# A change to a kernel

A Trainium2 kernel in raw Bass. Each change is traced through the code before it is run; then its result is given, and at the end why.

## The inputs

From the reference program:

~~~python
D_MODEL = 2048
BATCH = 1
SEQ = 256
DEPTH = 2
FFN_HIDDEN = ((8 * D_MODEL + 3 * 256 - 1) // (3 * 256)) * 256
SC_WIDTH = D_MODEL // 2
SC_KERNEL = 3
DN_HEADS = 8
DN_HEAD_DIM = 128
DN_WIDTH = DN_HEADS * DN_HEAD_DIM
DN_CONV = 4
DN_CHUNK = 64
HY_WIDTHS = [SC_WIDTH, SC_WIDTH, SC_WIDTH, 3 * DN_WIDTH, DN_WIDTH, DN_HEADS, DN_HEADS]
HY_COLS = sum(HY_WIDTHS)
NSA_HEADS = 16
NSA_KV_HEADS = 4
NSA_HEAD_DIM = 128
NSA_KV_WIDTH = NSA_KV_HEADS * NSA_HEAD_DIM
CMP_BLOCK = 32
CMP_STRIDE = 16
CMP_HIDDEN = 2 * NSA_HEAD_DIM
SEL_BLOCK = 64
N_SELECT = 16
WINDOW = 512
SEL_Q_BLOCK = 16
WIN_Q_BLOCK = 128
NSA_WIDTHS = [NSA_HEADS * NSA_HEAD_DIM] + [NSA_KV_WIDTH] * 6 + [3 * NSA_HEADS]
NSA_COLS = sum(NSA_WIDTHS)
ATTN_SCALE = NSA_HEAD_DIM ** -0.5
ROPE_THETA = 10000.0
LN_EPS = 1e-5
NORM_EPS = 1e-6
NEG_INF = -1e30
DEEPNORM_ALPHA = (2 * DEPTH) ** 0.25
DEEPNORM_BETA = (8 * DEPTH) ** -0.25
N_EVEN = (DEPTH + 1) // 2
N_ODD = DEPTH // 2
~~~

The reference program's inputs, by name, type and shape:

~~~text
x: float32 [1, 256, 2048]
positions: int32 [1, 256]
ln_mix_g: float32 [2, 2048]
ln_mix_b: float32 [2, 2048]
ln_ffn_g: float32 [2, 2048]
ln_ffn_b: float32 [2, 2048]
ffn_w_in: float32 [2, 2048, 11264]
ffn_w_out: float32 [2, 5632, 2048]
hy_w_in: float32 [1, 2048, 7184]
sc_conv_w: float32 [1, 3, 1024]
dn_conv_w: float32 [1, 4, 3072]
dn_a_log: float32 [1, 8]
dn_dt_bias: float32 [1, 8]
dn_norm_w: float32 [1, 128]
hy_w_out: float32 [1, 2048, 2048]
nsa_w_in: float32 [1, 2048, 5168]
cmp_pos_k: float32 [1, 32, 128]
cmp_w1_k: float32 [1, 4096, 256]
cmp_w2_k: float32 [1, 256, 128]
cmp_pos_v: float32 [1, 32, 128]
cmp_w1_v: float32 [1, 4096, 256]
cmp_w2_v: float32 [1, 256, 128]
nsa_w_out: float32 [1, 2048, 2048]
~~~

## The kernel

This version passes the check below. Parts that the changes do not touch are left out, as marked.

~~~python
from contextlib import ExitStack
import numpy as np
import concourse.bass as bass
from concourse import mybir
F32 = mybir.dt.float32
F32R = mybir.dt.float32r
I32 = mybir.dt.int32
ALU = mybir.AluOpType
ACT = mybir.ActivationFunctionType
AX = mybir.AxisListType
ds = bass.ds
P = 128
D = 2048
KT = D // P
SEQ = 256
NT = SEQ // P
DEPTH = 2
FFN = ((8 * D + 3 * 256 - 1) // (3 * 256)) * 256
FT = FFN // P
CH = 512
# ... lines 21 to 23 left out
NH, NG = 16, 4
# ... lines 25 to 27 left out
NCMP = SEQ // STRIDE - CMPB // STRIDE + 1
# ... lines 29 to 43 left out
def at(c, i=None, per=0):
    return c if i is None else i * per + c
class Plan:
    def __init__(self):
        self.slab, self.chunk = {}, {}
# ... lines 49 to 57 left out
def trunk(nc, x_in, positions, ln_mix_g, ln_mix_b, ln_ffn_g, ln_ffn_b, ffn_w_in, ffn_w_out,
# ... lines 59 to 62 left out
    S, C = plan.slab, plan.chunk
    ctx = ExitStack()
    with ctx:
        def sem(name):
            return ctx.enter_context(nc.semaphore(name))
# ... lines 68 to 82 left out
        a_hi = sb("a_hi", [P, 4, SEQ], F32R)
        a_lo = sb("a_lo", [P, 4, SEQ], F32R)
# ... lines 85 to 89 left out
        ident = sb("ident", [P, P])
# ... lines 91 to 106 left out
        used = 0
# ... lines 108 to 142 left out
        hT = big[:, 0:FT * SEQ].rearrange("p (f t) -> p f t", f=FT)
        yt_flat = yt[:, :, :].rearrange("p a t -> p (a t)")
        sg = yt_flat[:, 0:1024].rearrange("p (t n) -> p t n", t=NT)
        hid = yt_flat[:, 1024:2048].rearrange("p (t n) -> p t n", t=NT)
        used = 0
# ... lines 148 to 186 left out
        bank = [ctx.enter_context(nc.psum_tensor(f"bank{n}", [P, 512], F32)) for n in range(8)]
        def pair(c):
            return bank[2 * (c % 2)], bank[2 * (c % 2) + 1]
        slab_in = [sem(f"slab_in{n}") for n in range(RAW_SLOTS)]
        first_in = [sem(f"first_in{n}") for n in range(RAW_SLOTS)]
        w_hi_ready, w_lo_ready = sem("w_hi_ready"), sem("w_lo_ready")
        half_used = sem("half_used")
        a_hi_ready, a_lo_ready = sem("a_hi_ready"), sem("a_lo_ready")
        pair_free = [sem(f"pair_free{n}") for n in range(2)]
        sp_ready = [sem(f"sp_ready{n}") for n in range(4)]
        sp_free = [sem(f"sp_free{n}") for n in range(4)]
        x_in_sem, xt_in, small_in, nsa_in, w2_in = sem("x_in_sem"), [sem(f"xt_in{q}") for q in range(8)], sem("small_in"), sem("nsa_in"), sem("w2_in")
        gb_in, out_done = sem("gb_in"), sem("out_done")
        consts, pool_chain, x_scaled = sem("consts"), sem("pool_chain"), sem("x_scaled")
        dve, act_done = sem("dve"), sem("act_done")
# ... lines 202 to 208 stand in the diff
        base_in_ready = sem("base_in_ready")
        for_act, for_pe, from_act, gb_free = sem("for_act"), sem("for_pe"), sem("from_act"), sem("gb_free")
        block = ctx.enter_context(nc.Block())
        def pair(c):
            return bank[2 * (c % 2)], bank[2 * (c % 2) + 1]
        K, n_uses = {}, 0
        def uses(names):
            nonlocal n_uses
            for name in names:
                K[name] = n_uses
                n_uses += 1
        uses([("ba",)])
        uses([("norm", u) for u in range(8)])
        uses([("gc",)])
        uses([("ktok", hh) for hh in range(2)] + [("vtok", t, hh) for t in range(NT) for hh in range(2)])
        for t, hh in units:
            uses([("row", t, hh), ("beta", t, hh), ("kk", t, hh), ("kq", t, hh)])
        for n in range(len(BLOCKS)):
            for t, hh in units:
                uses([("g", t, n, hh)] + [("xT", t, hh)] * (n == 0))
            uses([("x", t, n, hh) for t, hh in units])
            if n < len(BLOCKS) - 1:
                uses([("tT", t, n, hh) for t, hh in units])
        uses([("v", 0, hh) for hh in range(2)] + [("s", hh) for hh in range(2)])
        for hh in range(2):
# ... lines 234 to 240 stand in the diff
            uses([("c", g, t)] + [("s", g, t, b, k) for b in range(2) for k in range(t + 1)])
        def probs_use(g, t):
            uses([("cT", g, t)] + [("pT", g, t, b, k) for b in range(2) for k in range(t + 1)])
        def outputs_use(g, t):
            uses([("co", g, t)] + [("po", g, t, b) for b in range(2)])
        uses([("q", a) for a in range(2)])
        scores_use(0, 0)
        for g in range(NG):
            scores_use(g, 1)
            if g:
                uses([("oT", g - 1, 1)])
            probs_use(g, 0)
            outputs_use(g, 0)
            uses([("oT", g, 0)])
            probs_use(g, 1)
            if g < NG - 1:
                uses([("q", 2 * g + 2 + a) for a in range(2)])
# ... lines 258 to 264 stand in the diff
            return bank[4 + K[name] % 4]
        def wait_sp(eng, name, i=None, per=0):
            eng.wait_ge(sp_ready[K[name] % 4], at(K[name] // 4 + 1, i, per // 4))
        HEAD = ("ffn0", "vs", "ffn1", "fout1")
        OUTER = (("out0", KT), ("fout0", FT), ("out1", KT), ("fout1", FT))
        TAIL = 3
        EARLY = {"out0": KT // 2, "out1": KT - HPG}
        def acc_bank(n, t, c):
            return pair(C[HEAD[n]] + t)[c] if c < 2 else bank[4 + 2 * t + c - 2]
        def turned_bank(n, t, q):
            return acc_bank(n, 1, q) if t else acc_bank(n, 0, (2, 3, 1, 2)[q])
# ... lines 276 to 279 left out
        def weights_of(h):
            where, p = spared.get(h, (0, 4))
            if p // 4 in (0, 2):
                return spare_hi[where][:, p % 4, :], spare_lo[where][:, p % 4, :]
            return w_hi[:, h % HL_SLOTS, :], w_lo[:, h % HL_SLOTS, :]
        def slot_before(h):
# ... lines 286 to 291 stand in the diff
            return slice(4 * q, 4 * q + 4), slice(t * P, (t + 1) * P)
        def turn_no(n, t, q):
            return 8 * n + 4 * t + q + 1
        def wait_sp_read(eng, name):
            eng.wait_ge(sp_free[K[name] % 4], K[name] // 4 + 1)
        chunk_end = {}
# ... lines 298 to 331 left out
        def _(sp):
            def slab(s, src, view, i=None, per=0):
                if s >= RAW_SLOTS:
                    sp.wait_ge(w_lo_ready, at(2 * (s - RAW_SLOTS) + 2, i, 2 * per))
                sp.dma_start(view(raw[:, s % RAW_SLOTS, :]), src).then_inc(slab_in[s % RAW_SLOTS], 16)
# ... lines 337 to 340 left out
            def small(name, w):
                lo = w.shape[-1] - P
                slab(S[name], w[:, lo:lo + P].rearrange("(k p) n -> p k n", p=P),
                     lambda v: v.rearrange("p (k n) -> p k n", k=KT))
            def chunk(s, w, col, i=None, per=0):
                for quad in range(4):
                    slab(s + quad, cols(w, quad, col), as_in, i, per)
            def outer(name, w, n):
                with sp.Fori(0, n // 4) as i:
                    for j in range(4):
                        slab(S[name] + j, w[ds(i * 512 + j * P, P), :], lambda v: v, i, 4)
            def ffn(name, layer):
# ... lines 353 to 360 left out
            for p in range(8):
                quad, hf = divmod(p, 2)
                v = slice(2 * p, 2 * p + 2)
                sp.dma_start(yt[:, v, :], x_by_feature[:, v, :]).then_inc(xt_in[p], 16)
                sp.dma_start(as_in(raw[:, quad, :])[:, 2 * hf:2 * hf + 2, :], cols(w, quad, slice(3 * SC, 3 * SC + CH))[:, 2 * hf:2 * hf + 2, :])\
                  .then_inc((slab_in if hf else first_in)[quad], 16)
# ... lines 367 to 405 left out
            for t, col, by, n in pieces:
                sp.wait_ge(by, n)
                sp.dma_start(out[0, t * P:(t + 1) * P, col], x[:, t, col]).then_inc(out_done, 16)
# ... lines 409 to 488 left out
        A0 = {"out0": 0, "fout0": KT, "out1": KT + FT, "fout1": 2 * KT + FT}
# ... lines 490 to 494 left out
        def _(act):
            h_next = [0]
            def halves(count, i=None, per=0):
                for _ in range(count):
                    h = h_next[0]
                    if h >= 2 * total_slabs:
                        return
                    if h < 2 * RAW_SLOTS:
                        act.wait_ge((slab_in if h % 2 else first_in)[h // 2], 16)
                    elif h % 2 == 0:
                        act.wait_ge(slab_in[h // 2 % RAW_SLOTS], at(16 * (h // 2 // RAW_SLOTS + 1), i, 2 * per))
                    if slot_before(h) is not None:
                        act.wait_ge(half_used, at(slot_before(h) + 1, i, per))
                    act.activation(weights_of(h)[0], half_of(h), ACT.Copy).then_inc(w_hi_ready, 1)
                    h_next[0] += 1
            def loop_over(n, per_halves, body):
                with act.Fori(0, n) as i:
                    body(i)
                h_next[0] += (n - 1) * per_halves
            def chunk_in(c, i=None, per=0):
                act.wait_ge(half_used, at(chunk_end[c], i, 16 * per))
                return pair(c)
            def early_split(name, kt):
                act.wait_ge(half_used, 2 * S[name])
                if name == "out1":
                    for t in range(NT):
                        wait_sp_read(act, ("oT", kt // HPG, t))
                act.activation(xt_hi[:, kt, :], outer_src(name)[:, kt, :], ACT.Copy).then_inc(a_hi_ready, 1)
            def late_halves(name, n):
                for kt in range(EARLY[name]):
                    if kt < n - EARLY[name]:
                        early_split(name, EARLY[name] + kt)
# ... lines 527 to 550 stand in the diff
                act.activation(rstd[:, t:t + 1], mv[:, t, 1:2], ACT.Sqrt, bias=eps_ln[:, :]).then_inc(std_ready, 1)
            def normalise(n, t):
                act.wait_ge(nmr_ready, NT * n + t + 1)
                for c in range(2):
                    v = x[:, t, c * D // 2:(c + 1) * D // 2]
                    act.activation(v, v, ACT.Identity, bias=nmr[:, t:t + 1], scale=rstd[:, t:t + 1]).then_inc(x_normed, 1)
            def turned_y(n, t, q):
                tok = feature(t, q)[1]
                act.wait_ge(xT_ready, turn_no(n, t, q))
                src = turned_bank(n, t, q)
                for a in range(4):
                    kt = 4 * q + a
                    ins = act.activation(yt[:, kt, tok], src[:, a * P:(a + 1) * P], ACT.Identity,
                                         bias=lnT[:, 1, kt:kt + 1], scale=lnT[:, 0, kt:kt + 1])
                ins.then_inc(yt_by_act, 1)
            def turned_hi(n, t, q):
                kts, tok = feature(t, q)
# ... lines 568 to 571 left out
                act.activation(xt_hi[:, kts, tok], yt[:, kts, tok], ACT.Copy).then_inc(xt_hi_ready, 1)
            def ln(n):
# ... lines 574 to 589 left out
                halves(2)
                turned_y(n, 1, 1)
                turned_hi(n, 1, 0)
                turned_hi(n, 1, 1)
                halves(1)
                turned_y(n, 1, 3)
# ... lines 596 to 617 stand in the diff
                def body(i):
# ... lines 619 to 633 stand in the diff
                act.wait_ge(xt_in[p], 16)
                act.activation(xt_hi[:, 2 * p:2 * p + 2, :], yt[:, 2 * p:2 * p + 2, :], ACT.Copy).then_inc(xt_hi_ready, 1)
                halves(1)
            def qkv_turn(k, i=None):
                for j in range(2):
                    halves(LEAD if k + j == 0 else 8, i, 16)
                    c = C["qkv"] + 2 * k + j
                    b = chunk_in(c, i, 1)
                    act.wait_ge(stage_free, at(2 * k + j + 1, i, 2))
                    for n in range(2):
                        ins = act.activation(conv_in[:, j, 2 * n:2 * n + 2, :],
                                             b[n][:, :].rearrange("p (f t) -> p f t", f=2), ACT.Copy)
                    ins.then_inc(pair_free[c % 2], 1)
            qkv_turn(0)
            loop_over(2, 16, lambda i: qkv_turn(1, i))
            halves(2)
            act.activation(ba_out, chunk_in(C["ba"])[0][:, 0:SEQ], ACT.Copy).then_inc(pair_free[C["ba"] % 2], 1)
# ... lines 651 to 657 left out
            def norm(u):
                wait_sp(act, ("norm", u))
                if u:
                    act.wait_ge(for_act, u)
                act.activation(norm_q, sp_bank(("norm", u))[:, :].rearrange("p (h d) -> p h d", h=4),
                               ACT.Sqrt, bias=eps_nm[:, :]).then_inc(sp_free[K[("norm", u)] % 4], 1)
            act.wait_ge(consts, 3)
            soft, expA = sm[:, 9, :], misc_w[:, 120:128]
            for j in range(2):
                for n in range(3):
                    m = 3 * j + n
                    if m == 0:
                        halves(8)
                        wait_sp(act, ("ba",))
                        act.activation(sm[:, 0:NT, :], last_cols(("ba",), 2 * DNH), ACT.Copy).then_inc(sp_free[K[("ba",)] % 4], 1)
# ... lines 673 to 689 left out
                    if n == 0:
# ... lines 691 to 696 left out
                        ins.then_inc(pair_free[c % 2], 1)
# ... lines 698 to 704 left out
            def put(name, dst, n=512):
                wait_sp(act, name)
                act.activation(dst, sp_bank(name)[:, 0:n].rearrange("p (h d) -> p h d", h=4), ACT.Copy)\
                   .then_inc(sp_free[K[name] % 4], 1)
# ... lines 709 to 714 left out
            def z_out(j):
# ... lines 716 to 719 left out
                ins.then_inc(pair_free[c % 2], 1)
# ... lines 721 to 791 left out
            def keep_values(n, c):
# ... lines 793 to 795 left out
                ins.then_inc(pair_free[c % 2], 1)
            halves(3)
            keep_values(0, C["vs"])
            for n, kv in enumerate(("kc", "vc")):
                if n:
                    halves(2)
                    c = C["gates"]
                    act.activation(gates_out, chunk_in(c)[0][:, 0:SEQ], ACT.Copy).then_inc(pair_free[c % 2], 1)
                halves(8)
                if n:
                    wait_sp(act, ("gates",))
                    act.activation(gates, last_cols(("gates",), 3 * NH), ACT.Sigmoid).then_inc(sp_free[K[("gates",)] % 4], 1)
# ... lines 808 to 811 left out
                ins.then_inc(pair_free[c % 2], 1)
                if n == 0:
                    rotary_tables()
            def put_hT(name):
                wait_sp(act, name)
                act.activation(cmp_hT[:, :, 0:NCG], sp_bank(name)[:, 0:128].rearrange("p (k n) -> p k n", k=2)[:, :, 0:NCG],
                               ACT.Copy).then_inc(sp_free[K[name] % 4], 1)
            for b in range(2):
# ... lines 820 to 827 left out
                act.activation(cmp_h[0:NCG], sums, ACT.Gelu_apprx_tanh).then_inc(pair_free[c % 2], 1)
            def rope_stage(c, n_for):
# ... lines 830 to 833 left out
                ins.then_inc(pair_free[c % 2], 1)
# ... lines 835 to 842 left out
            act.activation(vcmp[0:NCMP], sp_bank(name)[0:NCMP, :].rearrange("p (g d) -> p g d", g=NG), ACT.Copy)\
               .then_inc(sp_free[K[name] % 4], 1)
# ... lines 845 to 862 left out
            def probs_T(g, t):
                name = ("cT", g, t)
                wait_sp(act, name)
                act.activation(pT_cmp[0:NCMP], sp_bank(name)[0:NCMP, :], ACT.Copy).then_inc(sp_free[K[name] % 4], 1)
                for b in range(2):
                    for k in range(t + 1):
                        name = ("pT", g, t, b, k)
                        wait_sp(act, name)
                        act.activation(pT_buf[b][:, k, :], sp_bank(name)[:, :], ACT.Copy).then_inc(sp_free[K[name] % 4], 1)
# ... lines 872 to 914 left out
        def _(dv):
            h_next = [0]
            n_own, n_pe, n_act = [0], [0], [0]
            def own(ins, i=None, per=0):
                n_own[0] += 1
                ins.then_inc(dve, 1)
                dv.wait_ge(dve, at(n_own[0], i, per))
# ... lines 922 to 932 left out
            def halves(count, i=None, per=0):
                for _ in range(count):
                    h = h_next[0]
                    if h >= 2 * total_slabs:
                        return
                    hi, lo = weights_of(h)
                    dv.wait_ge(w_hi_ready, at(h + 1, i, per))
                    dv.tensor_tensor(lo, half_of(h), hi.bitcast(F32), ALU.subtract).then_inc(w_lo_ready, 1)
                    h_next[0] += 1
            def loop_over(n, per_halves, body, per_own=0):
                o = n_own[0]
                with dv.Fori(0, n) as i:
                    body(i)
                assert n_own[0] == o + per_own
                n_own[0] += (n - 1) * per_own
                h_next[0] += (n - 1) * per_halves
            def chunk_in(c, i=None, per=0):
                dv.wait_ge(half_used, at(chunk_end[c], i, 16 * per))
                return pair(c)
            def chunk_staged(c, i=None, per=0):
                dv.wait_ge(pair_free[c % 2], at(c // 2 + 1, i, per))
# ... lines 954 to 957 left out
            def early_split(name, kt):
                dv.wait_ge(a_hi_ready, A0[name] + kt + 1)
                dv.tensor_tensor(xt_lo[:, kt, :], outer_src(name)[:, kt, :], xt_hi[:, kt, :].bitcast(F32), ALU.subtract)\
                  .then_inc(a_lo_ready, 1)
            def late_halves(name, n):
                for kt in range(EARLY[name]):
                    if kt < n - EARLY[name]:
                        early_split(name, EARLY[name] + kt)
# ... lines 966 to 972 stand in the diff
                    col = kt if i is None else ds(i * 4 + kt, 1)
# ... lines 974 to 990 stand in the diff
                    dv.wait_ge(bank_whole, 7 * n + 4 * t + c + 1)
                else:
                    dv.wait_ge(half_used, 2 * (S[("out0", "fout0", "out1", "fout1")[n]] + (FT if n % 2 else KT)))
                v = x[:, t, c * CH:(c + 1) * CH]
                own(dv.scalar_tensor_tensor(v, v, ALPHA, acc_bank(n, t, c)[:, :], ALU.mult, ALU.add))
                ins = dv.bn_stats(stats[:, t, c, :], v)
# ... lines 997 to 1006 left out
            def turned_y(n, t, q):
                tok = feature(t, q)[1]
                dv.wait_ge(xT_ready, turn_no(n, t, q))
                src = turned_bank(n, t, q)
# ... lines 1011 to 1015 left out
            def turned_lo(n, t, q):
                kts, tok = feature(t, q)
# ... lines 1018 to 1053 left out
            def residual(n, j):
                t, c = j // 2, j % 2
                v, w = x[:, t, c * D // 2:(c + 1) * D // 2], slice(c * D // 2, (c + 1) * D // 2)
# ... lines 1057 to 1064 left out
            def last_ln(n):
                first_moments(n)
                dv.wait_ge(gb_in, 48 * (n + 1))
                scale(n, 0)
                result(0, slice(0, D // 2))
                for c in range(4):
                    moments(n, 1, c)
                inverse(n, 1)
# ... lines 1073 to 1107 stand in the diff
                dv.wait_ge(xt_hi_ready, p + 1)
                dv.tensor_tensor(xt_lo[:, v, :], yt[:, v, :], xt_hi[:, v, :].bitcast(F32), ALU.subtract).then_inc(xt_lo_ready, 1)
                halves(1)
            dv.wait_ge(consts, 3)
            own(dv.tensor_reduce(low_half[:, 4:5], low_half[:, 0:4], AX.X, ALU.add))
            own(dv.tensor_scalar(low_half[:, 5:6], low_half[:, 4:5], -1.0, None, ALU.mult))
            halves(LEAD)
            dv.wait_ge(small_in, 16 * 5)
            def conv(dst, src, w, taps, i=None, per=0, per_halves=0):
                for tap in range(taps):
                    for f in range(4):
                        wv = w(f, taps - 1 - tap)
                        if tap == 0:
                            ins = dv.tensor_scalar(dst[:, f, :], src[:, f, :], wv, None, ALU.mult)
                        else:
                            ins = dv.scalar_tensor_tensor(dst[:, f, tap:], src[:, f, 0:SEQ - tap], wv, dst[:, f, tap:],
# ... lines 1124 to 1157 left out
            for j in range(2):
# ... lines 1159 to 1169 left out
                ins.then_inc(pair_free[(c + 1) % 2], 1)
                dv.wait_ge(pair_free[(c + 1) % 2], (c + 1) // 2 + 1)
# ... lines 1172 to 1188 left out
                ins.then_inc(pair_free[(c + 2) % 2], 1)
# ... lines 1190 to 1195 left out
            dv.tensor_tensor(kdec, b[:, 16:24], gc_[:, 0:8], ALU.subtract).then_inc(sp_free[K[name] % 4], 1)
            dv.wait_ge(sp_free[K[name] % 4], K[name] // 4 + 1)
# ... lines 1198 to 1209 left out
            def sp_out(ins, name):
                ins.then_inc(sp_free[K[name] % 4], 1)
# ... lines 1212 to 1363 left out
            def block_sum(b):
                chunk_staged(C["vc" if b else "kc"])
                for hf in range(2):
                    lo = slice(16 * hf, 16 * hf + 16)
                    for g in range(NG):
                        src = kcT[:, b, g, 16 * hf:16 * hf + 16 * NCMP].rearrange("p (n l) -> p l n", l=16)
# ... lines 1370 to 1419 left out
            def put_T(k, dst):
                for a in range(2):
                    dv.wait_ge(sp_ready[(k + a) % 4], (k + a) // 4 + 1)
                    dv.tensor_copy(dst(a), bank[4 + (k + a) % 4][:, :].rearrange("p (h t) -> p h t", h=2)).then_inc(sp_free[(k + a) % 4], 1)
# ... lines 1424 to 1468 left out
            def branches(g, t):
                if g or t:
                    wait_sp(dv, ("oT", *before(g, t)))
# ... lines 1472 to 1530 left out
        def _(pe):
            n_pe = [0]
            def sp_use(name, i=None, per=0):
                k = K[name]
                if k >= 4:
                    pe.wait_ge(sp_free[k % 4], at(k // 4, i, per // 4))
                return bank[4 + k % 4]
            def sp_done(ins, name):
                ins.then_inc(sp_ready[K[name] % 4], 1)
            def handed(name):
                pe.wait_ge(for_pe, FP[name])
            def used(ins, h=None):
                ins.then_inc(half_used, 1)
            def passes(dst, l_hi, l_lo, r_hi, r_lo, start, stop, shared=False):
                pe.matmul(dst, l_hi, r_hi, start=start, stop=False, skip_group_check=shared)
                pe.matmul(dst, l_hi, r_lo, start=False, stop=False, skip_group_check=shared)
                return pe.matmul(dst, l_lo, r_hi, start=False, stop=stop, skip_group_check=shared)
            def half_in_chunk(s, quad, hf, b, by_token, i=None, per=0):
                h = 2 * (s + quad) + hf
                pe.wait_ge(w_lo_ready, at(h + 1, i, 2 * per))
                for kk in range(2):
                    kt = 4 * quad + 2 * hf + kk
                    cols = slice(kk * CH, (kk + 1) * CH)
                    hi, lo = (w[:, cols] for w in weights_of(h))
# ... lines 1555 to 1564 left out
            def slab_in_chunk(s, quad, b, by_token, i, per, m, after):
                for hf in range(2):
                    if m is not None:
                        pe.wait_ge(xt_lo_ready, 2 * quad + hf + 1)
# ... lines 1569 to 1571 left out
            def chunk(s, c, by_token, i=None, per=0, between=None, m=None, after=None):
                if c >= 2:
                    pe.wait_ge(pair_free[c % 2], at(c // 2, i, per // 2))
                b = pair(c)
                if between:
                    after = {2: between}
                for quad in range(4):
                    slab_in_chunk(s, quad, b, by_token, i, 4 * per, m, after)
            def small(s, c):
                if c >= 2:
                    pe.wait_ge(pair_free[c % 2], c // 2)
                b = pair(c)[0]
                for hf in range(2):
                    h = 2 * s + hf
                    pe.wait_ge(w_lo_ready, h + 1)
                    for kk in range(KT // 2):
                        kt = hf * (KT // 2) + kk
                        cols = slice(kk * P, (kk + 1) * P)
                        ins = passes(b[:, 0:SEQ], w_hi[:, h % HL_SLOTS, cols], w_lo[:, h % HL_SLOTS, cols],
                                     xt_hi[:, kt, :], xt_lo[:, kt, :], kt == 0, kt == KT - 1)
                    used(ins)
            def small_T(name, c, src):
                pe.wait_ge(pair_free[c % 2], c // 2 + 1)
                b = sp_use((name,))
# ... lines 1596 to 1644 stand in the diff
                        tile(kt, range(NT), i)
                tile(n - 4, range(NT))
# ... lines 1647 to 1653 stand in the diff
                    h = 2 * (S[name] + kt) + hf
                    pe.wait_ge(w_lo_ready, at(h + 1, i, 8))
                    for cc in range(2):
# ... lines 1657 to 1663 stand in the diff
                h0 = 2 * (S[name] + n - 2)
                for t in range(NT):
                    v = slice(t * P, (t + 1) * P)
                    outer_tile(name, norm, n - TAIL, [t])
                    for c in range(4):
                        hf, cols = c // 2, slice(c % 2 * CH, (c % 2 + 1) * CH)
                        for k in range(2):
                            kt, h = n - 2 + k, h0 + 2 * k + hf
                            hi, lo = act_tile(name, kt)
                            pe.wait_ge(w_lo_ready, h + 1)
                            pe.wait_ge(a_lo_ready, A0[name] + kt + 1)
                            w = [part_[:, cols] for part_ in weights_of(h)]
                            ins = passes(acc_bank(norm, t, c)[:, :], hi[:, v], lo[:, v], *w, False, k == 1)
                            if t and c == 1 and k == 0:
                                ins.then_inc(half_used, 1)
                            if t and c == 3:
                                ins.then_inc(half_used, 1 if k else 2)
# ... lines 1681 to 1697 left out
            def head(n):
                s, b = S[HEAD[n]], pair(C[HEAD[n]])
                def tokens_of(t, quad):
                    pe.wait_ge(xt_lo_ready, 8 + turn_no(n, t, quad))
                    for hf in range(2):
                        h = 2 * (s + quad) + hf
                        pe.wait_ge(w_lo_ready, h + 1)
                        for kk in range(2):
                            kt, v = 4 * quad + 2 * hf + kk, slice(t * P, (t + 1) * P)
                            w = [part_[:, kk * CH:(kk + 1) * CH] for part_ in weights_of(h)]
                            ins = passes(b[t][:, :], xt_hi[:, kt, v], xt_lo[:, kt, v], *w, kt == 0, kt == KT - 1)
                        if t:
                            used(ins)
                        elif hf == 0 and quad >= 2:
                            x_tile_T(n, 1, 2 * quad - 4)
                            x_tile_T(n, 1, 2 * quad - 3)
                x_tile_T(n, 0, 3)
                for t in range(NT):
                    for quad in range(4):
# ... lines 1717 to 1742 stand in the diff
            chunk(S["qkv"] + 4, C["qkv"] + 1, False)
            with pe.Fori(0, 2) as i:
                for j in range(2):
                    chunk(S["qkv"] + 8 + 4 * j, C["qkv"] + 2 + j, False, i, 2)
            small(S["ba"], C["ba"])
            def squares_sum(u):
                pe.wait_ge(act_done, u + 1)
                name = ("norm", u)
                b = sp_use(name)
                sp_done(pe.matmul(b[:, :], ones[:, :], norm_sq.rearrange("p h d -> p (h d)"), start=True, stop=True), name)
            def decays():
                handed(("g",))
                b = sp_use(("gc",))
                pe.matmul(b[:, 0:16], upper[:, :], sm[:, 3, :], start=True, stop=True)
                sp_done(pe.matmul(b[:, 16:24], ones[:, :], sm[:, 3, 0:8], start=True, stop=True), ("gc",))
# ... lines 1758 to 1773 left out
            def z_halves(count):
                for _ in range(count):
                    j, m = divmod(n_z[0], 8)
                    c = C["z0"] + j
                    if m == 0:
                        pe.wait_ge(pair_free[c % 2], c // 2)
# ... lines 1780 to 1827 left out
            def out_halves(count, norm=0, name="out0"):
                for _ in range(count):
                    col, kt = divmod(n_out[0], EARLY[name])
                    h = 2 * S[name] + n_out[0]
                    pe.wait_ge(a_lo_ready, A0[name] + kt + 1)
                    pe.wait_ge(w_lo_ready, h + 1)
# ... lines 1834 to 1855 left out
            for c in (C["z0"], C["z1"]):
                pe.wait_ge(pair_free[c % 2], c // 2 + 1)
# ... lines 1858 to 1890 left out
            def hidden_T(name, c):
                pe.wait_ge(pair_free[c % 2], c // 2 + 1)
                b = sp_use(name)
                for k in range(2):
                    ins = pe.transpose(b[:, 64 * k:64 * k + NCG], cmp_h[0:NCG, k * P:(k + 1) * P], ident[0:NCG, 0:NCG])
                sp_done(ins, name)
# ... lines 1897 to 1920 left out
            for b_ in range(2):
                c = C["w1"] + b_
                pe.wait_ge(pair_free[c % 2], c // 2)
# ... lines 1924 to 1926 left out
                for q in range(8):
                    h = 2 * (S["w1"] + 4 * b_) + q
                    pe.wait_ge(w_lo_ready, h + 1)
# ... lines 1930 to 1952 left out
            def first():
# ... lines 1954 to 2015 left out
            def fill(count):
                for _ in range(count):
                    if n_q[0] < 8 * NG:
                        j, m = divmod(n_q[0], 8)
                        c = C["q"] + j
                        if m == 0:
                            pe.wait_ge(pair_free[c % 2], c // 2)
                        half_in_chunk(S["q"] + 4 * j, m // 2, m % 2, pair(c), True)
                        n_q[0] += 1
                    else:
                        if n_out[0] == 0:
                            for c in (C["q"] + NG - 2, C["q"] + NG - 1):
                                pe.wait_ge(pair_free[c % 2], c // 2 + 1)
# ... lines 2029 to 2091 left out
~~~

## The check

Each version is built for the chip and then run in the instruction-level simulator with its race detector on. The run must end, and the outputs must be finite and agree with the reference within bounds. A version can fail by a data race, a semaphore race, a deadlock, NaN or inf, wrong values, a read of memory that it has not written, or a refusal by the build. The simulator fills memory that was never written with NaN and refuses most reads of bytes that still belong to an earlier tile.

## Change 1, to the kernel above

~~~diff
--- before.py
+++ after.py
@@ -202,7 +202,7 @@
         var_ready, std_ready, nmr_ready, x_normed = sem("var_ready"), sem("std_ready"), sem("nmr_ready"), sem("x_normed")
         xt_hi_ready, xt_lo_ready = sem("xt_hi_ready"), sem("xt_lo_ready")
         stage_free, silu_done = sem("stage_free"), sem("silu_done")
-        hid_ready = sem("hid_ready")
+        hT_ready = sem("hT_ready")
         bank_whole, xT_ready, yt_by_act, yt_by_dve = sem("bank_whole"), sem("xT_ready"), sem("yt_by_act"), sem("yt_by_dve")
         ident_ready, out_ready = sem("ident_ready"), sem("out_ready")
         out_by_pool = sem("out_by_pool")
@@ -234,7 +234,6 @@
             uses([("ks", hh), ("qs", hh)])
         uses([("o", 0, hh) for hh in range(2)] + [("v", 1, hh) for hh in range(2)] + [("o", 1, hh) for hh in range(2)])
         uses([("y", t, hh) for t in range(NT) for hh in range(2)])
-        uses([("ffn", 0, n) for n in range(2 * FFN // CH)])
         uses([("gates",), ("kh",), ("kcmp",), ("kcmpT",), ("vh",), ("vcmp",)])
         uses([("kv", b, a) for b in range(2) for a in range(2)])
         def scores_use(g, t):
@@ -258,7 +257,6 @@
                 scores_use(g + 1, 0)
             outputs_use(g, 1)
         uses([("oT", NG - 1, 1)])
-        uses([("ffn", 1, n) for n in range(2 * FFN // CH)])
         def softmax_row(t, n):
             return sm[:, (4 + n if t == 0 else 1 + n), :]
         def sp_bank(name):
@@ -286,6 +284,7 @@
             if h in spared:
                 return h - 8 if spared[h][1] >= 4 else None
             return h - HL_SLOTS if h >= HL_SLOTS else None
+        PAIRS = FFN // CH
         Y_BY_DVE = ((0, 0), (1, 0), (1, 2))
         Y_BY_ACT = ((0, 1), (0, 2), (0, 3), (1, 1), (1, 3))
         def feature(t, q):
@@ -527,24 +526,26 @@
                     halves(1)
                 for kt in range(EARLY[name], n):
                     halves(2 if kt < n - 2 else n - 1 - kt)
-            def outer(name, n, between=None):
+            def outer(name, n):
                 src = outer_src(name)
                 def split(kt, i=None):
                     act.wait_ge(half_used, at(2 * (S[name] + kt) - 6, i, 8))
                     col = kt if i is None else ds(i * 4 + kt, 1)
                     s_ = src[:, col, :]
                     act.activation(a_hi[:, kt % 4, :], s_, ACT.Copy).then_inc(a_hi_ready, 1)
-                ahead = 2 if name[0] == "f" else 1
                 def quad(kt, i=None):
                     for j in range(4):
-                        if kt + j + ahead < n:
-                            split(kt + j + ahead, i)
-                        halves(2 if kt + j < n - 2 or i is not None else (n - 1 - kt - j) * (ahead == 1), i, 8)
-                for kt in range(ahead):
+                        if kt + j + 2 < n:
+                            split(kt + j + 2, i)
+                        halves(2 if kt + j < n - 2 or i is not None else 0, i, 8)
+                layer = int(name[-1])
+                act.wait_ge(hT_ready, PAIRS * (layer + 1) - 1)
+                for kt in range(2):
                     split(kt)
-                if ahead == 2:
-                    between()
-                loop_over(n // 4 - 1, 8, lambda i: quad(0, i))
+                halves(1)
+                loop_over(n // 4 - 2, 8, lambda i: quad(0, i))
+                act.wait_ge(hT_ready, PAIRS * (layer + 1))
+                quad(n - 8)
                 quad(n - 4)
             def root(n, t):
                 act.wait_ge(var_ready, NT * n + t + 1)
@@ -596,22 +597,14 @@
                 turned_hi(n, 1, 2)
                 turned_hi(n, 1, 3)
             def ffn(layer):
-                c0, k0 = C[f"ffn{layer}"], K[("ffn", layer, 0)]
-                n_sg = layer * (FFN // CH)
+                c0 = C[f"ffn{layer}"]
                 def gate(c, n, i=None):
                     b = chunk_in(c, i, 2)
-                    if n_sg + n > 0:
-                        act.wait_ge(hid_ready, at(n_sg + n, i, 2))
+                    if n:
+                        act.wait_ge(pair_free[(c - 1) % 2], at((c - 1) // 2 + 1, i, 2))
                     for t in range(NT):
                         ins = act.activation(sg[:, t, :], b[t][:, :], ACT.Silu)
                     ins.then_inc(pair_free[c % 2], 1)
-                def put_hT(k, f, i=None):
-                    for a in range(2):
-                        act.wait_ge(sp_ready[(k + a) % 4], at((k + a) // 4 + 1, i, 1))
-                        col = slice(f + 2 * a, f + 2 * a + 2) if i is None else ds(i * 8 + f + 2 * a, 2)
-                        dst = hT[:, col, :]
-                        act.activation(dst, bank[4 + (k + a) % 4][:, :].rearrange("p (a t) -> p a t", a=2),
-                                       ACT.Copy).then_inc(sp_free[(k + a) % 4], 1)
                 halves(3)
                 gate(c0, 0)
                 halves(8)
@@ -619,15 +612,9 @@
                     for n in range(2):
                         halves(8, i, 32)
                         gate(c0 + 2 + 2 * n, 1 + n, i)
-                        put_hT(k0 + 2 * n, 4 * n, i)
                         halves(8, i, 32)
                 loop_over(5, 32, body)
-                def last_hT():
-                    halves(1)
-                    put_hT(k0 + 20, 40)
-                    for a in range(2):
-                        act.wait_ge(sp_free[(k0 + 20 + a) % 4], (k0 + 20 + a) // 4 + 1)
-                outer(f"fout{layer}", FT, last_hT)
+                outer(f"fout{layer}", FT)
             def last_cols(name, n):
                 return sp_bank(name)[:, 0:SEQ].rearrange("p (t m) -> p t m", t=NT)[:, :, P - n:]
             for p in range(8):
@@ -966,7 +953,7 @@
                     halves(1)
                 for kt in range(EARLY[name], n):
                     halves(2 if kt < n - 2 else n - 1 - kt)
-            def outer(name, n, between=None):
+            def outer(name, n, between, turn):
                 src = outer_src(name)
                 def split(kt, i=None):
                     dv.wait_ge(a_hi_ready, at(A0[name] + kt + 1, i, 4))
@@ -974,17 +961,19 @@
                     s_ = src[:, col, :]
                     dv.tensor_tensor(a_lo[:, kt % 4, :], s_, a_hi[:, kt % 4, :].bitcast(F32), ALU.subtract)\
                       .then_inc(a_lo_ready, 1)
-                ahead = 2 if name[0] == "f" else 1
-                def quad(kt, i=None):
+                def quad(kt, i=None, turn=None):
                     for j in range(4):
-                        if kt + j + ahead < n:
-                            split(kt + j + ahead, i)
-                        halves(2 if kt + j < n - 2 or i is not None else (n - 1 - kt - j) * (ahead == 1), i, 8)
-                for kt in range(ahead):
+                        if kt + j + 2 < n:
+                            split(kt + j + 2, i)
+                        for k in range(2 if kt + j < n - 2 or i is not None else 0):
+                            halves(1, i, 8)
+                            if turn:
+                                turn(2 * j + k)
+                for kt in range(2):
                     split(kt)
-                if ahead == 2:
-                    between()
-                loop_over(n // 4 - 1, 8, lambda i: quad(0, i))
+                between()
+                quad(0, None, turn)
+                loop_over(n // 4 - 2, 8, lambda i: quad(4, i))
                 quad(n - 4)
             def moments(n, t, c):
                 if 4 * t + c < 7:
@@ -1073,35 +1062,42 @@
                 for c in range(4):
                     result(1, slice(c * CH, (c + 1) * CH))
             def ffn(layer):
-                c0, k0 = C[f"ffn{layer}"], K[("ffn", layer, 0)]
-                n_hid = layer * (FFN // CH)
-                def up(c, k, first, i=None):
-                    chunk_staged(c - 1, i, 2)
-                    b = chunk_in(c, i, 2)
-                    if not first:
-                        for a in range(2):
-                            dv.wait_ge(sp_ready[(k - 2 + a) % 4], at((k - 2 + a) // 4 + 1, i, 1))
+                c0 = C[f"ffn{layer}"]
+                def up(n):
+                    c = c0 + 2 * n + 1
+                    chunk_staged(c - 1)
+                    b = chunk_in(c)
                     for t in range(NT):
                         ins = dv.tensor_tensor(hid[:, t, :], b[t][:, :], sg[:, t, :], ALU.mult)
-                        ins.then_inc(hid_ready if t else pair_free[c % 2], 1)
+                    ins.then_inc(pair_free[c % 2], 1)
+                def turn(n, k):
+                    if k == 0:
+                        chunk_staged(c0 + 2 * n + 1)
+                    for m in (2 * k, 2 * k + 1):
+                        a, c = divmod(m, 4)
+                        tok, feat = slice(32 * a, 32 * a + 32), slice(32 * c, 32 * c + 32)
+                        src = hid[tok, :, :].rearrange("p t (f n) -> p t f n", f=4)[:, :, :, feat]
+                        dst = hT[feat, 4 * n:4 * n + 4, :].rearrange("p f (t m) -> p t f m", t=NT)[:, :, :, tok]
+                        ins = dv.transpose(dst, src)
+                    if k == 7:
+                        ins.then_inc(hT_ready, 1)
                 halves(3)
                 for j in range(4):
                     halves(2)
                     residual(2 * layer, j)
-                up(c0 + 1, k0, True)
-                def body(i):
-                    for n in range(2):
-                        halves(16, i, 32)
-                        up(c0 + 3 + 2 * n, k0 + 2 + 2 * n, False, i)
-                loop_over(4, 32, body)
-                halves(16)
-                up(c0 + 19, k0 + 18, False)
-                halves(16)
+                up(0)
+                for n in range(PAIRS - 1):
+                    for k in range(8):
+                        halves(1)
+                        turn(n, k)
+                    halves(8)
+                    if n < PAIRS - 2:
+                        up(n + 1)
                 def last_up():
-                    up(c0 + 21, k0 + 20, False)
+                    up(PAIRS - 1)
                     mark().then_inc(gb_free, 1)
                     halves(1)
-                outer(f"fout{layer}", FT, last_up)
+                outer(f"fout{layer}", FT, last_up, lambda k: turn(PAIRS - 1, k))
             dv.memset(sm[:, 15, :], 0.0).then_inc(stage_free, 2)
             for p in range(8):
                 v = slice(2 * p, 2 * p + 2)
@@ -1596,49 +1592,23 @@
                 for t in range(NT):
                     ins = pe.transpose(b[:, t * P:(t + 1) * P], src[:, t * P:(t + 1) * P], ident[:, :])
                 sp_done(ins, (name,))
-            def outer(name, n, layer, last_hidden=None):
-                c, k = chunks_before[name], ks_before[name][-1]
+            def outer(name, n):
+                c = chunks_before[name]
                 norm = [o[0] for o in OUTER].index(name)
-                def sp_read(n_last):
-                    for a in range(n_last):
-                        pe.wait_ge(sp_free[(k - a) % 4], (k - a) // 4 + 1)
-                def pair_read(c_last):
-                    pe.wait_ge(pair_free[c_last % 2], c_last // 2 + 1)
-                def begin(banks, last):
-                    for kt in range(2):
-                        pe.wait_ge(a_lo_ready, A0[name] + kt + 1)
-                        for hf in range(2):
-                            h = 2 * (S[name] + kt) + hf
-                            pe.wait_ge(w_lo_ready, h + 1)
-                            for t in range(NT):
-                                v = slice(t * P, (t + 1) * P)
-                                for cc in range(2):
-                                    acc = acc_bank(norm, t, 2 * hf + cc)
-                                    if acc in banks:
-                                        w = [part_[:, cc * CH:(cc + 1) * CH] for part_ in weights_of(h)]
-                                        ins = passes(acc[:, :], a_hi[:, kt % 4, v], a_lo[:, kt % 4, v], *w, kt == 0, False)
-                            if last:
-                                used(ins)
+                pe.wait_ge(a_lo_ready, A0[name] + 1)
+                for hf, t in ((0, 0), (1, 0), (1, 1), (0, 1)):
+                    h = 2 * S[name] + hf
+                    pe.wait_ge(w_lo_ready, h + 1)
+                    if hf == 0:
+                        pe.wait_ge(pair_free[(c + t) % 2], (c + t - 2) // 2 + 1)
+                    v = slice(t * P, (t + 1) * P)
+                    for cc in range(2):
+                        w = [part_[:, cc * CH:(cc + 1) * CH] for part_ in weights_of(h)]
+                        ins = passes(acc_bank(norm, t, 2 * hf + cc)[:, :], a_hi[:, 0, v], a_lo[:, 0, v], *w, True, False)
+                ins.then_inc(half_used, 2)
                 def tile(kt, tokens, i=None):
-                    outer_tile(name, norm, kt, tokens, i, kt == 0)
-                pair_read(c - 2)
-                if last_hidden:
-                    others = [bank[4 + (k + a) % 4] for a in range(3)][1:]
-                    assert len(others) == 2
-                    pe.wait_ge(sp_free[(k - 2) % 4], (k - 2) // 4 + 1)
-                    pe.wait_ge(sp_free[(k - 3) % 4], (k - 3) // 4 + 1)
-                    free = list(pair(c - 2)) + others
-                    begin(free, False)
-                    last_hidden()
-                    pair_read(c - 1)
-                    sp_read(2)
-                    begin([b for b in bank if b not in free], True)
-                else:
-                    pair_read(c - 1)
-                    sp_read(4)
-                    for kt in range(2):
-                        tile(kt, range(NT))
-                for kt in range(2, 4):
+                    outer_tile(name, norm, kt, tokens, i)
+                for kt in range(1, 4):
                     tile(kt, range(NT))
                 with pe.Fori(0, n // 4 - 2) as i:
                     for kt in range(4, 8):
@@ -1647,7 +1617,7 @@
                 outer_tail(name, norm, n)
             def act_tile(name, kt):
                 return (xt_hi[:, kt, :], xt_lo[:, kt, :]) if name in EARLY else (a_hi[:, kt % 4, :], a_lo[:, kt % 4, :])
-            def outer_tile(name, norm, kt, tokens, i=None, first=False):
+            def outer_tile(name, norm, kt, tokens, i=None):
                 pe.wait_ge(a_lo_ready, at(A0[name] + kt + 1, i, 4))
                 hi, lo = act_tile(name, kt)
                 for hf in range(2):
@@ -1657,7 +1627,7 @@
                         for t in tokens:
                             v = slice(t * P, (t + 1) * P)
                             w = [part_[:, cc * CH:(cc + 1) * CH] for part_ in weights_of(h)]
-                            ins = passes(acc_bank(norm, t, 2 * hf + cc)[:, :], hi[:, v], lo[:, v], *w, first and i is None, False)
+                            ins = passes(acc_bank(norm, t, 2 * hf + cc)[:, :], hi[:, v], lo[:, v], *w, False, False)
                     if tokens[-1] == NT - 1:
                         used(ins)
             def outer_tail(name, norm, n):
@@ -1717,26 +1687,13 @@
                         tokens_of(t, quad)
             def ffn(layer):
                 s0, c0 = S[f"ffn{layer}"], C[f"ffn{layer}"]
-                n_hid = layer * (FFN // CH)
-                def hidden_T(pair_no, n_h, i=None):
-                    pe.wait_ge(hid_ready, at(n_h, i, 2))
-                    for a in range(2):
-                        name = ("ffn", layer, 2 * pair_no + a)
-                        b = sp_use(name, i, 4)
-                        for f in range(2):
-                            for t in range(NT):
-                                ins = pe.transpose(b[:, f * SEQ + t * P:f * SEQ + (t + 1) * P],
-                                                   hid[:, t, (2 * a + f) * P:(2 * a + f + 1) * P], ident[:, :])
-                        sp_done(ins, name)
                 head(2 * layer)
                 chunk(s0 + 4, c0 + 1, True)
                 with pe.Fori(0, 5) as i:
                     for n in range(2):
-                        chunk(s0 + 8 + 8 * n, c0 + 2 + 2 * n, True, i, 4, lambda: hidden_T(n, n_hid + n + 1, i))
+                        chunk(s0 + 8 + 8 * n, c0 + 2 + 2 * n, True, i, 4)
                         chunk(s0 + 12 + 8 * n, c0 + 3 + 2 * n, True, i, 4)
-                outer(f"fout{layer}", FT, layer, lambda: hidden_T(10, n_hid + 11))
-            order = {"out0": ("y", 1, 1), "fout0": ("ffn", 0, 21), "out1": ("oT", NG - 1, NT - 1), "fout1": ("ffn", 1, 21)}
-            ks_before = {n: range(K[last] + 1) for n, last in order.items()}
+                outer(f"fout{layer}", FT)
             chunks_before = {"out0": C["ffn0"], "fout0": C["vs"], "out1": C["ffn1"], "fout1": C["fout1"]}
             chunk(S["qkv"], C["qkv"], False, m=0)
             pe.wait_ge(ident_ready, 1)
~~~

### Trace

1. Hunks in order.
 - Semaphore `hid_ready` is replaced by `hT_ready`.
 - The `("ffn", layer, n)` uses go, 22 per layer, so every `K` after `("y",...)` drops by 22.
 - `PAIRS = FFN // CH` is added.
 - ACT `outer`: always 2 splits ahead, waits on `hT_ready`, loop `n // 4 - 2`, then `quad(n - 8)`, `quad(n - 4)`.
 - ACT `ffn`: `gate` waits on `pair_free`; `put_hT` and `last_hT` go.
 - DVE `outer`: a `turn` callback in a first unrolled quad, then a loop from `quad(4, i)`.
 - DVE `ffn`: unrolled; `turn` transposes `hid` into `hT` in 32x32 blocks.
 - PE `outer`: a new first tile over all eight banks; `begin`, `sp_read` and `first` go.
 - PE `ffn`: `hidden_T`, `order` and `ks_before` go.

2. Sizes. FFN = (16384 + 767)//768*256 = 22*256 = 5632, FT = 44, PAIRS = 11. Chunks run c0..c0+21; gate n is c0+2n, up n is c0+2n+1.

3. Does the transpose compute the right thing? For m = 4a+c, `src` is `hid[32a.., t, f*128+32c..]`, shape [32, 2, 4, 32]. `dst` is `hT[32c.., 4n+f, t*128+32a..]`, also [32, 2, 4, 32]. Each inner 32 columns on 32 partitions form one block, and the block (t, f) lands transposed in block (t, f). k = 0..7 gives m = 0..15, all 16 (a, c) pairs. Element hid[token, feature] reaches hT[feature%128, tile, token]. The Trainium skill says DVE transposes independent 32x32 blocks from SBUF to SBUF, which is what is used. Each operand has at most three free dims, all in SBUF, one input, starts at 0/32/64/96. No rule seen is broken.

4. Is the read of `hid` ordered after the write on the same engine? DRAIN alone does not make such a read safe. `up(n)` ends with `ins.then_inc(pair_free[c % 2], 1)` on t = 1, and `turn(n, 0)` begins with `chunk_staged(c0 + 2 * n + 1)`, waiting for c//2+1, exactly that increment. The queue is strict FIFO, so t = 0 is done too. `up(n+1)` overwrites `hid` after 8 more halves; that write after read is ordered through its `chunk_in`, since PE raises the `half_used` count it waits for only after waiting on `w_lo_ready` of halves that DVE made after `turn(n, 7)`.

5. `sg`: may `gate` overwrite it early? For n > 0 ACT waits `pair_free[(c-1)%2] >= (c-1)//2+1`. At c = c0+2 this is up(0)'s increment; in the loop each trip covers four chunks, two per parity, so `i, 2` is right; the last trip's c0+20 waits for up(9). `up` in turn waits `chunk_staged(c - 1)` for the gate. For layer 1, n = 0, the old wait on up(10) of layer 0 is gone, but fout0's first tile waited for that up on PE, and ACT's `chunk_in(c0)` follows PE far later. Ordered.

6. PSUM pair release: old `pair_free` fired at t = 0, now at t = 1, after both banks are read. The next PE chunk of that parity waits c//2. This is stricter.

7. Half counts. ACT: 3 + 8 + 5*32 = 171, then 1 = 172, then 9*8 + 8 + 4 = 84. DVE: 3 + 8 + 10*16 = 171, then 1 in `last_up`, then 8 + 72 + 4 = 84. The old version had 10*8 + 4 = 84. All agree.

8. Splits. ACT: 0, 1; loop trip 0 takes 2..5, trip 4 takes 18..21, trip 8 takes 34..37; then 38..41, then 42, 43. DVE: 0, 1; quad(0) 2..5; loop trip 0 takes 6..9, trip 8 takes 38..41; then 42, 43. Wait values `A0 + kt + 1` with step 4 match, and kt%4 slots agree.

9. Are `hT` columns ready? Ten turns cover columns 0..39 and give 10 increments; ACT waits 11*(layer+1)-1, i.e. 10 or 21, then reads at most 37. It waits for 11 or 22 before `quad(36)`, whose splits reach 40 and 41. DVE reads `hT` only after `a_hi_ready` from the matching ACT split, so its own transposes are complete by a semaphore. turn(10) writes 40..43 while ACT reads 2..37: disjoint bytes.

10. Could turn(10) deadlock? ACT stops at 11 after split 37. DVE finishes turn(10) inside quad(0), needing splits 2..5 and 8 halves, all supplied by ACT loop trip 0. Before that, DVE splits 0 and 1 need ACT after gate(10); gate(10) needs up(9), which DVE issued one round earlier. up(10) then needs chunk c0+21, whose 176 relative halves are covered: `gate(c0)` after `halves(3)` needs 8, so at least 5 were pre-made, 5 + 171 = 176. No cycle.

11. Slot reuse at the start: split 4 waits half_used 2S+2, i.e. tile 0 done. ACT and DVE have each made at least 5+176 relative halves by then, above the 178 that tile 0 needs. Tile 0 also needs up(10), already issued by DVE before its quad(0). It clears.

12. PE first tile. `c` is C["vs"], taken as c0+22. (0,0) waits `pair_free[c%2] >= (c-2)//2+1`, the gate chunk c0+20, then writes that pair. (1,0) and (1,1) write banks 4,5 and 6,7. (0,1) waits (c-1)//2+1, up(10), before its pair. Each bank gets one start=True matmul group, and later tiles use start=False. `half_used` rises by 2 at the end, covering both halves. Tiles 1..3, 4..39, 40, then the tail from 41 complete 44.

13. Banks 4..7 lost the `sp_free` waits. Who last read them? No FFN transpose uses them now; the readers were the LN turns, and `head` waited `xt_lo_ready` up to turn (1, 3), which follows those reads. Closed.

14. K shift: 22 mod 4 = 2 moves later scratch uses to other banks. `sp_use`, `wait_sp`, `put_T` all derive bank and count from K, so printed lines stay consistent. Layer 0 lines that might mention `ks_before`, or anything bound to a bank number, are left out.

15. What else sits in `big` when turn(0) writes `hT`? up(0) follows ACT's gate and PE's head, so earlier reads by both are done. The Pool lines are left out.

16. Weighing: no fault follows from the printed lines. The riskiest new access is the DVE read of `hid` and write of `hT`, closed by `chunk_staged(c0 + 2 * n + 1)` and by `act.wait_ge(hT_ready, ...)`. The forecast is a pass, with residual risk in the left-out lines.

Verdict before the run: it passes the check (chance of passing: 82 in 100).

### Result

The version passed the check.

## Why change 1 passed

A near version failed with a data race:

~~~text
PsumBankConflict: PSUM bank conflict (core 0): PE WRITE(bank1) and the earlier DVE READ(bank1) both use PSUM bank 1, partitions 0-31, and nothing orders them: the earlier instruction is DVE instruction #881 and engine PE is only synchronized with DVE instructions through #880.
Prior Instruction I-5011 : DVE TensorTensor out=[dt.float32@yt_58_set+1536:[[4096, 128], [1, 512]]] in=[dt.float32@bank1_set:[[512, 128], [1, 512]], dt.float32@yt_58_set+512:[[4096, 128], [1, 512]]] op=AluOpType.mult  update:S[hid_ready]++1
[cut]
~~~

From that version to this one (the hunks that bear on the fault; 3 others are left out):

~~~diff
--- before.py
+++ after.py
@@ -1064,21 +1063,20 @@
                     result(1, slice(c * CH, (c + 1) * CH))
             def ffn(layer):
-                c0, n_hid = C[f"ffn{layer}"], layer * PAIRS
-                def up(n, i=None):
+                c0 = C[f"ffn{layer}"]
+                def up(n):
                     c = c0 + 2 * n + 1
-                    chunk_staged(c - 1, i, 2)
-                    b = chunk_in(c, i, 2)
+                    chunk_staged(c - 1)
+                    b = chunk_in(c)
                     for t in range(NT):
                         ins = dv.tensor_tensor(hid[:, t, :], b[t][:, :], sg[:, t, :], ALU.mult)
-                        ins.then_inc(hid_ready if t else pair_free[c % 2], 1)
-                def turn(n, k, i=None):
+                    ins.then_inc(pair_free[c % 2], 1)
+                def turn(n, k):
                     if k == 0:
-                        dv.wait_ge(hid_ready, at(n_hid + n + 1, i, 2))
-                    col = slice(4 * n, 4 * n + 4) if i is None else ds(i * 8 + 4 * n, 4)
+                        chunk_staged(c0 + 2 * n + 1)
                     for m in (2 * k, 2 * k + 1):
                         a, c = divmod(m, 4)
                         tok, feat = slice(32 * a, 32 * a + 32), slice(32 * c, 32 * c + 32)
                         src = hid[tok, :, :].rearrange("p t (f n) -> p t f n", f=4)[:, :, :, feat]
-                        dst = hT[feat, col, :].rearrange("p f (t m) -> p t f m", t=NT)[:, :, :, tok]
+                        dst = hT[feat, 4 * n:4 * n + 4, :].rearrange("p f (t m) -> p t f m", t=NT)[:, :, :, tok]
                         ins = dv.transpose(dst, src)
                     if k == 7:
~~~

The fragile place is the release of the PSUM pair that `up` reads. `up(n)` makes two DVE reads, `b[0]` then `b[1]`, and PE may overwrite both once `pair_free[c % 2]` rises. The line that keeps this right is `ins.then_inc(pair_free[c % 2], 1)` placed after the `t` loop, so it rides on the second read.

The near version had `ins.then_inc(hid_ready if t else pair_free[c % 2], 1)`: the first read released the pair. Its message shows this: DVE #881 reads `bank1`, writes `hid` at `yt` +1536 (t = 1) and updates `hid_ready`, while PE is synchronized only through #880, likely the t = 0 read. The PE write itself is cut off, so which chunk or outer tile it belongs to is not shown.

The starting kernel had the same early release, but there PE's `hidden_T` ran `pe.wait_ge(hid_ready, ...)` before the next write to that pair, in the following gate chunk or in `last_hidden()`. Change 1 removes `hidden_T`, so between `up(PAIRS - 1)` and the first outer tile `pair_free` alone must cover both banks.

The deciding rule is in the message, that a bank shared by two engines needs an ordering. The Trainium skill's PSUM page says the same per bank and quadrant and calls a collision a hardware error. A chip run of either version is not run.

The trace in hindsight. The forecast was right. Step 6 decided it: the release moved from t = 0 to t = 1, "after both banks are read"; step 12 carried it to the first outer tile through `(c - 1)//2+1`. Step 6 calls this only "stricter" and does not say that removing `hidden_T` made it necessary, and step 16 names `hid` and `hT` as riskiest instead. Recounted: 171, 172 and 84 halves, splits 34..37 in trip 8, and tiles 1..3, 4..39, 40 hold. Steps 14 and 15 rested on left-out lines; the pass settles those doubts for the simulator only.

To carry over. When a change removes a consumer that waited on a second semaphore, check whether the remaining release is attached to the last read of every bank it frees, not the first.
